# A change to a kernel

A Trainium2 kernel in raw Bass. Each change is traced through the code before it is run; then its result is given, and at the end why.

## The inputs

From the reference program:

~~~python
D_MODEL = 1024
BATCH = 1
SEQ = 512
DEPTH = 1
DEC_BATCH = 1
DEC_SEQ = 512
PAST_LEN = 128
MEM_LEN = 256
MLA_HEADS = 8
QK_NOPE_DIM = 64
QK_ROPE_DIM = 32
V_HEAD_DIM = 64
Q_LORA_RANK = 384
KV_LORA_RANK = 256
MLA_WIDTH = MLA_HEADS * V_HEAD_DIM
FNET_GROUPS = 4
FNET_GROUP_DIM = 128
FNET_WIDTH = FNET_GROUPS * FNET_GROUP_DIM
MIX_WIDTH = MLA_WIDTH + FNET_WIDTH
IN_WIDTH = Q_LORA_RANK + KV_LORA_RANK + QK_ROPE_DIM + FNET_WIDTH
XATTN_HEADS = 4
XATTN_HEAD_DIM = D_MODEL // XATTN_HEADS
D_FF = -(-8 * D_MODEL // (3 * 256)) * 256
ROPE_BASE = 10000.0
Q_BLOCK = 128
NORM_EPS = 1e-6
kernel_name = "hymba_mla_fnet_memory_encoder"
_drawn_inputs = setup_inputs
def setup_inputs(seed: int = 0) -> dict:
    key = jax.random.key(seed)
    ks = jax.random.split(key, 24)
    f32 = jnp.float32
    def w(k, shape, fan_in):
        return jax.random.normal(k, shape, f32) * (fan_in ** -0.5)
    def gain(k, shape):
        return 1.0 + 0.01 * jax.random.normal(k, shape, f32)
    L = DEPTH
    return {
        "x_prompt": jax.random.normal(ks[0], (BATCH, SEQ, D_MODEL), f32),
        "x_sample": jax.random.normal(ks[1], (DEC_BATCH, DEC_SEQ, D_MODEL), f32),
        "mem_prompt": jax.random.normal(ks[2], (BATCH, MEM_LEN, D_MODEL), f32),
        "mem_sample": jax.random.normal(ks[3], (DEC_BATCH, MEM_LEN, D_MODEL), f32),
        "ln_mix_g": gain(ks[4], (L, D_MODEL)),
        "w_in": w(ks[5], (L, D_MODEL, IN_WIDTH), D_MODEL),
        "q_norm_g": gain(ks[6], (L, Q_LORA_RANK)),
        "w_uq": w(ks[7], (L, Q_LORA_RANK, MLA_HEADS * (QK_NOPE_DIM + QK_ROPE_DIM)), Q_LORA_RANK),
        "kv_norm_g": gain(ks[8], (L, KV_LORA_RANK)),
        "w_ukv": w(ks[9], (L, KV_LORA_RANK, MLA_HEADS * (QK_NOPE_DIM + V_HEAD_DIM)), KV_LORA_RANK),
        "w_fnet": w(ks[10], (L, FNET_GROUPS, FNET_GROUP_DIM, FNET_GROUP_DIM), FNET_GROUP_DIM),
        "w_out": w(ks[11], (L, MIX_WIDTH, D_MODEL), MIX_WIDTH),
        "ln_x_g": gain(ks[12], (L, D_MODEL)),
        "mem_norm_g": gain(ks[13], (L, D_MODEL)),
        "w_xq": w(ks[14], (L, D_MODEL, D_MODEL), D_MODEL),
        "w_xkv": w(ks[15], (L, D_MODEL, 2 * D_MODEL), D_MODEL),
        "w_xo": w(ks[16], (L, D_MODEL, D_MODEL), D_MODEL),
        "ln_ffn_g": gain(ks[17], (L, D_MODEL)),
        "w_gate_up": w(ks[18], (L, D_MODEL, 2 * D_FF), D_MODEL),
        "w_down": w(ks[19], (L, D_FF, D_MODEL), D_FF),
        "final_norm_g": gain(ks[20], (D_MODEL,)),
    }
def setup_inputs(seed=0):
    import zlib
    import numpy as np
    out = dict(_drawn_inputs(seed))
    spreads = {}
    factors = {'ln_mix_g': 8.0,
     'q_norm_g': 8.0,
     'kv_norm_g': 8.0,
     'ln_x_g': 8.0,
     'mem_norm_g': 8.0,
     'ln_ffn_g': 8.0,
     'final_norm_g': 5.908}
    for name, (base, spread) in spreads.items():
        noise = np.random.default_rng([zlib.crc32(name.encode()), seed]).standard_normal(out[name].shape)
        drawn = base * np.exp(spread * noise) if base else spread * noise
        out[name] = __import__('jax').numpy.asarray(drawn.astype(out[name].dtype))
    for name, factor in factors.items():
        out[name] = (out[name] * factor).astype(out[name].dtype)
    return out
~~~

## The kernel

This version passes the check below. Parts that the changes do not touch are left out, as marked.

~~~python
from contextlib import ExitStack
import numpy as np
import concourse.bass as bass
from concourse import mybir
F32 = mybir.dt.float32
F32R = mybir.dt.float32r
ALU = mybir.AluOpType
ACT = mybir.ActivationFunctionType
AX = mybir.AxisListType
ds = bass.ds
P = 128
BANK = 512
BANKS = 8
# ... lines 14 to 16 left out
    def __init__(self, sem, per, bias=0):
        self.sem, self.per, self.bias = sem, per, bias
    def at(self, g, n):
        return self.bias + g * self.per + n
# ... lines 21 to 37 left out
def build(nc, x, mem, tables, ln_pair, w_in, q_norm_g, w_uq, kv_norm_g, w_ukv, w_fnet, w_out, ln_x_g,
          mem_norm_g, w_xq, w_xkv, w_xo, w_gate_up, w_down, final_norm_g, y):
    G, S, D = x.shape
    M = mem.shape[1]
    QR, KR = w_uq.shape[0], w_ukv.shape[0]
    FG, FD = w_fnet.shape[0], w_fnet.shape[1]
    FW = FG * FD
    ROPE = w_in.shape[1] - QR - KR - FW
    HALF = ROPE // 2
    HEADS = 8
    DQ = w_uq.shape[1] // HEADS
# ... lines 49 to 54 left out
    T = S // P
    MT = M // P
    KD = D // P
    ZW = QR + KR + ROPE
    ZP = ZW // 2
    CQ, CK = QR // P, KR // P
    QP = HEADS * DQ // 2
    PAIRS = HEADS // 2
# ... lines 63 to 65 left out
    assert (T, FG, DV, ROOT, KD) == (4, 4, 64, T, 8) and DKV == P and FD == P and CHUNKS % 2 == 1
    OUT_ROWS = [(k + PAIRS) % KD for k in range(KD)]
    tiles, pass_end = [], {}
# ... lines 69 to 82 stand in the diff
    for name, count, product in order:
        TEN[name] = tenancies
        tenancies += count
        if product:
            weight, nk, col, n = product
# ... lines 88 to 99 left out
    with ctx:
        nc_base = (nc.sbuf_base + 63) // 64 * 64
        K = 1024
        def at(name, kb, shape, dt=F32):
            return nc.alloc_sbuf_tensor_at(name, shape, dt, offset=nc_base + int(kb * K))
        def sem(name):
            return ctx.enter_context(nc.semaphore(name))
# ... lines 107 to 113 left out
        dft_hi = at("dft_hi", 70, [P, 2, 4, P], F32R)
        dft_lo = at("dft_lo", 74, [P, 2, 4, P], F32R)
        cw_hi = at("cw_hi", 78, [P, FG, 2, P], F32R)
        cw_lo = at("cw_lo", 82, [P, FG, 2, P], F32R)
        act_hi = at("act_hi", 86, [P, KD, S], F32R)
        act_lo = at("act_lo", 102, [P, KD, S], F32R)
        R = 118
        dft_raw = at("dft_raw", R + 77, [P, 2, 4, P])
        chan_raw = at("chan_raw", R + 81, [P, 2, P])
        fnet_raw = at("fnet_raw", R + 82, [P, FG, P])
# ... lines 124 to 144 stand in the diff
        k_st = at("k_st", R + 28.5, [P, T, DQ])
        q_st = at("q_st", R + 30, [P, T, DQ])
        v_st = at("v_st", R + 32, [P, 2, T, 2 * DV], F32R)
        qt_hi = at("qt_hi", R + 36, [P, 2, S], F32R)
        qt_lo = at("qt_lo", R + 40, [P, 2, S], F32R)
        kt_hi = at("kt_hi", R + 80, [P, 2, S], F32R)
        kt_lo = at("kt_lo", R + 84, [P, 2, S], F32R)
        prob = at("prob", R + 44, [P, 2, T, S])
# ... lines 153 to 160 left out
        qx_hi = at("qx_hi", R + 32, [P, KD, S], F32R)
# ... lines 162 to 165 left out
        h2_tok = at("h2_tok", R + 44, [P, 2, D])
        m_tok = at("m_tok", R + 64, [P, MT, D])
# ... lines 168 to 183 left out
        ps = ctx.enter_context(nc.psum_tensor("ps", [P, BANKS, BANK], F32))
# ... lines 185 to 188 left out
        rowmax = stats[:, 32:40]
# ... lines 190 to 196 left out
        psum_full = Count(sem("psum_full"), tenancies, 8)
        psum_free = Count(sem("psum_free"), tenancies, 1)
# ... lines 199 to 217 left out
        hi_done = Count(sem("hi_done"), 0)
# ... lines 219 to 223 left out
        fodd_hi = Count(sem("fodd_hi"), FG)
        f_ready = Count(sem("f_ready"), FG)
        c_normed = Count(sem("c_normed"), 2 * T)
        krot = Count(sem("krot"), 6)
        qrot = Count(sem("qrot"), 6 * 2)
        staged = Count(sem("staged"), 2 * HEADS)
# ... lines 230 to 262 left out
        xo_free = Count(sem("xo_free"), 2 * XH)
# ... lines 264 to 272 stand in the diff
        scale = float(DQ) ** -0.5
        xscale = float(XD) ** -0.5
        def wait_tile_used(eng, g, w):
            if w in pass_end:
                eng.wait_ge(psum_full.sem, psum_full.at(g, pass_end[w]))
# ... lines 278 to 282 left out
        def ffn_used(eng, r, m):
# ... lines 284 to 298 left out
            else:
                eng.wait_ge(psum_full.sem, psum_full.at(G, first + (16 if j == 9 else 24) + r * 48))
        def swiglu_parts(i, chunk0, ten0):
# ... lines 302 to 316 stand in the diff
        @block.sync
        def _(sp):
# ... lines 319 to 351 left out
            def load_ffn(n, slot, src, shape3):
                sp.wait_ge(w_ready.sem, w_ready.at(G, n - RING + 1))
                dst = w_raw[:, slot, :]
                if shape3:
                    dst = dst.rearrange("p (s f) -> p s f", s=2)
# ... lines 357 to 382 left out
        def _(pool):
            pool.sem_inc(w_ready.sem, w_ready.bias)
            pool.sem_inc(y_ready.sem, y_ready.bias)
            def sub(out, whole, hi):
                return nc.gpsimd.tensor_tensor(out, whole, hi.bitcast(F32), ALU.subtract)
            def weight_lo(g, w):
                n = tiles[w % NW].shape[1]
# ... lines 390 to 398 stand in the diff
            sub(dft_lo[:], dft_raw[:], dft_hi[:]).then_inc(dft_ready, 1)
            for w in range(RING):
# ... lines 401 to 408 stand in the diff
                cos, sin = rope[:, 0], rope[:, 1]
                for i, (u, v) in enumerate(((a, cos), (b, sin), (b, cos), (a, sin))):
                    nc.gpsimd.tensor_tensor(k_rot[:, i], u, v, ALU.mult).then_inc(krot.sem, 1)
# ... lines 412 to 427 left out
            def head_out(g, h, pair, j, staging):
# ... lines 429 to 433 left out
                    pool.wait_ge(vs_ready.sem, vs_ready.at(g, min(h + 2, HEADS)))
# ... lines 435 to 452 stand in the diff
                    for j in range(2):
# ... lines 454 to 486 left out
        def _(act):
            def copy(out, in_):
                return nc.scalar.activation(out, in_, ACT.Copy)
# ... lines 490 to 496 left out
            def weights_hi(g, name, start=0, stop=None):
                nk = next(p[1] for m, _, p in order if m == name)
                for w in range(W[name] + start, W[name] + (nk if stop is None else stop)):
                    wait_tile_used(act, g, w)
                    weight_hi(g, w + RING)
            def square(g, n, src, junk, col, width):
                if n is not None:
                    act.wait_ge(squares.sem, squares.at(g, n))
                return nc.scalar.activation(junk, src, ACT.Square, scale=float(width) ** -0.5,
                                            accum_out=mean_sq[:, col:col + 1]).then_inc(squares.sem, 1)
            def root(g, n, start, cols):
                act.wait_ge(squares.sem, squares.at(g, n))
                nc.scalar.activation(std[:, start:start + cols], mean_sq[:, start:start + cols], ACT.Sqrt,
                                     bias=eps[:, 0:1]).then_inc(stds.sem, 1)
            def hi_out(g, ten, out, in_):
                act.wait_ge(psum_full.sem, psum_full.at(g, ten + 1))
                copy(out, in_).then_inc(hi_done.sem, 1)
            def bank(ten, n=BANK):
                return ps[:, ten % BANKS, 0:n]
            def tile4(ten):
                return bank(ten).rearrange("p (a b) -> p a b", b=P)
            def transposed_hi(g, name, t, dst, i=None):
                for j in range(2):
                    ten = TEN[name] + (2 * t if i is None else 0) + j
                    hi_out(g, ten, dst[:, 4 * j:4 * j + 4, (t if i is None else i) * P:((t if i is None else i) + 1) * P],
                           tile4(ten))
            def head_qk(g, h, slot):
                for j, dst in enumerate((qt_hi, kt_hi)):
                    act.wait_ge(qk_full.sem, qk_full.at(g, 2 * h + j + 1))
                    copy(dst[0:DQ, slot, :], ps[0:DQ, QK_BANK[j], :]).then_inc(qk_hi.sem, 1)
            def head_value(g, h, slot):
                act.wait_ge(t_full.sem, t_full.at(g, 5 * h - 5))
                copy(v_st[:, slot, :, 0:DV], kv_tok[:, :, ds(h * DKV + NOPE, DV)]).then_inc(vs_hi.sem, 1)
            def head_exp(g, h, slot, tiles=range(T)):
# ... lines 531 to 537 stand in the diff
                act.wait_ge(t_full.sem, t_full.at(g, 5 * h + b + 1))
                copy(pt_hi[:, b, :], ps[:, TV_BANK + (5 * slot + b) % 2, :]).then_inc(pt_hi_done.sem, 1)
            def head_low(g, h, slot):
                act.wait_ge(t_full.sem, t_full.at(g, 5 * h + 5))
                copy(y_low[0:DV, :], ps[DV:2 * DV, TV_BANK + (5 * slot + 4) % 2, :]).then_inc(y_low_done.sem, 1)
# ... lines 543 to 572 left out
            copy(dft_hi[:], dft_raw[:]).then_inc(const_mid, 1)
            for t in range(T):
                act.dma_start(x_res[:, T + t, :], x[1, t * P:(t + 1) * P, :]).then_inc(x1_in, 16)
            with act.Fori(0, G) as g:
                for f in range(KD):
# ... lines 578 to 613 stand in the diff
                with act.Fori(0, LOOPED) as i:
# ... lines 615 to 620 left out
                weights_hi(g, "out0", 0, 4)
                act.wait_ge(mem_in, (g + 1) * (MT + 1) * 16)
                for t in range(MT):
# ... lines 624 to 632 stand in the diff
                    square(g, None, x_res[:, g * T + t, :], junk2[:, t, :], t, D)
                root(g, 3 * T + MT, 0, T)
                for i, name in enumerate(("xk0", "xk1", "xv0", "xv1")):
                    weights_hi(g, name)
                    for f in range(4 if i < 2 else MT):
                        ten = TEN[name] + f
                        if i < 2:
# ... lines 640 to 651 stand in the diff
                        c = (h % 2) * T + t
# ... lines 653 to 656 left out
                def x_prob_t(h):
                    for b in range(MT):
                        act.wait_ge(xt_full.sem, xt_full.at(g, MT * h + b + 1))
                        copy(xpt_hi[:, h % 2, b, :], ps[:, XT_BANK[b], :]).then_inc(xt_hi.sem, 1)
                def x_out(h):
# ... lines 662 to 668 stand in the diff
# ... lines 669 to 734 left out
        def _(dve):
# ... lines 736 to 739 left out
            def sub(out, whole, hi):
                return nc.vector.tensor_tensor(out, whole, hi.bitcast(F32), ALU.subtract)
            def bank(ten, n=BANK):
                return ps[:, ten % BANKS, 0:n]
# ... lines 744 to 755 left out
            def transposed_lo(g, name, t, dst_hi, dst_lo):
                for j in range(2):
                    ten = TEN[name] + j
                    o = (slice(None), slice(4 * j, 4 * j + 4), slice(t * P, (t + 1) * P))
                    lo_out(g, HI[name] + j, ten, dst_lo[o], tile4(ten), dst_hi[o])
# ... lines 761 to 768 left out
            def head_qk(g, h, slot):
                for j, (hi, lo) in enumerate(((qt_hi, qt_lo), (kt_hi, kt_lo))):
                    dve.wait_ge(qk_hi.sem, qk_hi.at(g, 2 * h + j + 1))
                    sub(lo[0:DQ, slot, :], ps[0:DQ, QK_BANK[j], :], hi[0:DQ, slot, :]).then_inc(qk_free.sem, 1)
            def head_max(g, h, slot, half):
# ... lines 774 to 780 stand in the diff
# ... lines 781 to 812 left out
            def rotate_queries(g, i):
                q = q_tok[:, :, i * QP:(i + 1) * QP].rearrange("p t (h d) -> p t h d", d=DQ)
                a, b = q[:, :, :, NOPE:NOPE + HALF], q[:, :, :, NOPE + HALF:DQ]
                cos, sin = (rope[:, j].unsqueeze(2).broadcast_to([P, T, HEADS // 2, HALF]) for j in range(2))
                dve.wait_ge(psum_free.sem, psum_free.at(g, TEN[f"q{i}"] + T))
                for j, (u, v) in enumerate(((a, cos), (b, sin), (b, cos), (a, sin))):
                    nc.vector.tensor_tensor(q_rot[:, j], u, v, ALU.mult).then_inc(qrot.sem, 1)
                dve.wait_ge(qrot.sem, qrot.at(g, 6 * i + 4))
                nc.vector.tensor_tensor(a, q_rot[:, 0], q_rot[:, 1], ALU.subtract).then_inc(qrot.sem, 1)
                nc.vector.tensor_tensor(b, q_rot[:, 2], q_rot[:, 3], ALU.add).then_inc(qrot.sem, 1)
                dve.wait_ge(qrot.sem, qrot.at(g, 6 * i + 6))
# ... lines 824 to 846 left out
            with dve.Fori(0, G) as g:
                def norm_x(g, t, dst, gain, ten_used):
                    if ten_used is not None:
                        dve.wait_ge(psum_full.sem, psum_full.at(g, ten_used))
                    normed(dst, x_res[:, g * T + t, :], t, gain).then_inc(h_ready.sem, 1)
                for f in range(KD):
                    ten = TEN["norm1"] + f
                    lo_out(g, HI["norm1"] + f, ten, act_lo[:, f, :], bank(ten), act_hi[:, f, :])
                for c in range(FG):
# ... lines 856 to 870 stand in the diff
                    if c >= 2:
                        dve.wait_ge(f_ready.sem, f_ready.at(g, c - 1))
                    cs, fo = tile4(ten + 1), f_odd[:, c % 2]
                    nc.vector.tensor_copy(o1[:], cs[:, 2:4, :]).then_inc(o1_copied.sem, 1)
                    dve.wait_ge(o1_copied.sem, o1_copied.at(g, c + 1))
                    nc.vector.tensor_tensor(fo[:, 0, :], cs[:, 0, :], o1[:, 1, :], ALU.subtract)
                    nc.vector.tensor_tensor(fo[:, 1, :], cs[:, 1, :], o1[:, 0, :], ALU.add)
                    nc.vector.tensor_tensor(fo[:, 2, :], cs[:, 0, :], o1[:, 1, :], ALU.add)
# ... lines 879 to 916 stand in the diff
# ... lines 917 to 930 left out
                        lo_out(g, HI["mem"] + 2 * t + j, ten, mt_lo[o], tile4(ten), mt_hi[o])
# ... lines 932 to 935 left out
                for i, name in enumerate(("xk0", "xk1", "xv0", "xv1")):
# ... lines 937 to 939 left out
                    for f in range(4 if i < 2 else MT):
                        ten = TEN[name] + f
                        if i < 2:
                            lo_out(g, HI[name] + f, ten, kx_lo[:, 4 * i + f, :], bank(ten, M), kx_hi[:, 4 * i + f, :])
# ... lines 944 to 954 stand in the diff
                        dve.wait_ge(xs_full.sem, xs_full.at(g, 2 * h + p + 1))
                        nc.vector.tensor_reduce(rowmax[:, (h % 2) * T + 2 * p:(h % 2) * T + 2 * p + 2],
                                                ps[:, XS_BANK[h % 2 * 2 + p], :].rearrange("p (a b) -> p a b", b=M),
                                                AX.X, ALU.max).then_inc(xmaxed.sem, 1)
                    dve.wait_ge(xmaxed.sem, xmaxed.at(g, 2 * h + 2))
                    nc.vector.tensor_scalar(negmax[:, o], rowmax[:, o], -xscale, None, ALU.mult).then_inc(xnegated.sem, 1)
# ... lines 961 to 969 left out
                def x_prob_t(h):
                    for b in range(MT):
                        dve.wait_ge(xt_hi.sem, xt_hi.at(g, MT * h + b + 1))
                        sub(xpt_lo[:, h % 2, b, :], ps[:, XT_BANK[b], :], xpt_hi[:, h % 2, b, :]).then_inc(xt_free.sem, 1)
                def x_out(h):
                    for d in range(2):
                        dve.wait_ge(xo_hi.sem, xo_hi.at(g, 2 * h + d + 1))
                        sub(act_lo[:, 2 * h + d, :], ps[:, XO_BANK[d], :], act_hi[:, 2 * h + d, :]).then_inc(xo_free.sem, 1)
# ... lines 978 to 983 stand in the diff
# ... lines 984 to 1035 left out
        def _(pe):
# ... lines 1037 to 1039 left out
            def three(out, s_hi, s_lo, m_hi, m_lo, start, stop):
                nc.tensor.matmul(out, s_hi, m_hi, start=start, stop=False)
                nc.tensor.matmul(out, s_hi, m_lo, start=False, stop=False)
                return nc.tensor.matmul(out, s_lo, m_hi, start=False, stop=stop)
            def bank(ten, n=BANK):
                return ps[:, ten % BANKS, 0:n]
            def claim(g, ten):
                pe.wait_ge(psum_free.sem, psum_free.at(g, max(ten - BANKS + 1, 0)))
            def by_tokens(g, name, s_hi, s_lo, count, rows=None, before=None):
                nk, n = next((p[1], p[3]) for m, _, p in order if m == name)
# ... lines 1050 to 1057 stand in the diff
                            claim(g, TEN[name] + t)
                        o = slice(t * P, (t + 1) * P)
                        r = rows[k] if rows else k
                        last = three(bank(TEN[name] + t, n), s_hi[:, r, o], s_lo[:, r, o], w_hi[:, s, 0:n],
                                     w_lo[:, s, 0:n], k == 0, k == nk - 1)
                        if k == nk - 1:
# ... lines 1064 to 1074 stand in the diff
                        if k == 0:
# ... lines 1076 to 1083 left out
            def transpose_tokens(g, ten0, h_count, src):
                pe.wait_ge(h_ready.sem, h_ready.at(g, h_count))
                for j in range(2):
                    claim(g, ten0 + j)
                    for i in range(4):
                        o = slice((4 * j + i) * P, (4 * j + i + 1) * P)
                        last = nc.tensor.transpose(ps[:, (ten0 + j) % BANKS, i * P:(i + 1) * P], src[:, o], ident[:])
                    last.then_inc(psum_full.sem, 1)
# ... lines 1092 to 1105 left out
            def head_transposes(g, h):
                pe.wait_ge(staged.sem, staged.at(g, 2 * h + 2))
                for j, src in enumerate((q_st, k_st)):
                    pe.wait_ge(qk_free.sem, qk_free.at(g, 2 * h + j - 1))
                    for t in range(T):
                        last = nc.tensor.transpose(ps[0:DQ, QK_BANK[j], t * P:(t + 1) * P], src[:, t, :], ident[:])
                    last.then_inc(qk_full.sem, 1)
            def head_scores(g, h, slot, half):
                pe.wait_ge(qk_free.sem, qk_free.at(g, 2 * h + 2))
# ... lines 1115 to 1121 stand in the diff
                pe.wait_ge(prob_ready.sem, prob_ready.at(g, T * h + T))
# ... lines 1123 to 1135 left out
                last.then_inc(t_full.sem, 1)
# ... lines 1137 to 1148 stand in the diff
                            last = three(ps[:, ten % BANKS, i * 2 * P:(i + 1) * 2 * P], v_hi[:, c, o], v_lo[:, c, o],
                                         cw_hi[:, c].rearrange("p a d -> p (a d)"),
                                         cw_lo[:, c].rearrange("p a d -> p (a d)"), True, True)
                        last.then_inc(psum_full.sem, 1)
# ... lines 1153 to 1172 stand in the diff
                    for t in range(T):
# ... lines 1174 to 1187 stand in the diff
                def head_slot(g, h, slot, scores=True, qk=True):
# ... lines 1189 to 1202 left out
                    head_slot(g, h, h % 2, scores=h + 1 < HEADS, qk=h + 2 < HEADS)
# ... lines 1204 to 1224 stand in the diff
                    for p in range(2):
# ... lines 1226 to 1241 left out
                def x_out(h):
                    pe.wait_ge(xt_free.sem, xt_free.at(g, MT * h + MT))
                    for d in range(2):
                        if h >= 1:
                            pe.wait_ge(xo_free.sem, xo_free.at(g, 2 * (h - 1) + d + 1))
                        o = slice(h * XD + d * P, h * XD + (d + 1) * P)
                        for b in range(MT):
# ... lines 1249 to 1256 stand in the diff
                        x_scores(h + 2)
                    x_out(h)
                pe.wait_ge(xexps.sem, xexps.at(g, T * XH))
# ... lines 1260 to 1266 stand in the diff
                    m = GU * b + k
                    s = m % RING
                    pe.wait_ge(w_ready.sem, w_ready.at(G, m + 1))
                    pe.wait_ge(psum_free.sem, psum_free.at(G, NORM3[b] + k + 1))
# ... lines 1271 to 1329 left out
def kernel(**inputs):
# ... lines 1331 to 1336 left out
    G, S, D = arrays["x"].shape
# ... lines 1338 to 1351 left out
~~~

## The check

Each version is built for the chip and then run in the instruction-level simulator with its race detector on. The run must end, and the outputs must be finite and agree with the reference within bounds. A version can fail by a data race, a semaphore race, a deadlock, NaN or inf, wrong values, a read of memory that it has not written, or a refusal by the build. The simulator fills memory that was never written with NaN and refuses most reads of bytes that still belong to an earlier tile.

## Change 1, to the kernel above

~~~diff
--- before.py
+++ after.py
@@ -69,14 +69,16 @@
     W = {}
     TEN = {}
     order = [("norm1", 2 * T, None), ("u", 4, (w_in, KD, ZW, BANK)),
-             ("z0", T, (w_in, KD, 0, ZP)), ("z1", T, (w_in, KD, ZP, ZP)),
-             ("fourier", 12, None), ("c", CQ + CK, None),
-             ("q0", T, (w_uq, CQ, 0, QP)), ("q1", T, (w_uq, CQ, QP, QP)),
+             ("chan01", 4, None), ("z0", T, (w_in, KD, 0, ZP)),
+             ("chan23", 4, None), ("z1", T, (w_in, KD, ZP, ZP)),
+             ("positions", FG, None), ("c", CQ + CK, None),
+             ("q0", T, (w_uq, CQ, 0, QP)),
              ("kv0", T, (w_ukv, CK, 0, BANK)), ("kv1", T, (w_ukv, CK, BANK, BANK)),
+             ("q1", T, (w_uq, CQ, QP, QP)),
              ("out0", T, (w_out, KD, 0, BANK)), ("mem", 2 * MT, None), ("out1", T, (w_out, KD, BANK, BANK)),
              ("xk0", 4, (w_xkv, KD, 0, BANK)), ("n2t0", 2, None), ("xk1", 4, (w_xkv, KD, BANK, BANK)),
-             ("n2t1", 2, None), ("xv0", MT, (w_xkv, KD, D, BANK)), ("n2t2", 2, None),
-             ("xv1", MT, (w_xkv, KD, D + BANK, BANK)), ("n2t3", 2, None),
+             ("n2t1", 2, None), ("xv0", MT, (w_xkv, KD, D, BANK)), ("n2t2", 2, None), ("n2t3", 2, None),
+             ("xv1", MT, (w_xkv, KD, D + BANK, BANK)),
              ("xq0", 4, (w_xq, KD, 0, BANK)), ("xq1", 4, (w_xq, KD, BANK, BANK)),
              ("xo0", T, (w_xo, KD, 0, BANK)), ("xo1", T, (w_xo, KD, BANK, BANK))]
     tenancies = 0
@@ -124,21 +126,21 @@
         junk1 = at("junk1", R + 0, [P, T, D])
         gain_n = at("gain_n", R + 32, [P, D])
         h_tok = at("h_tok", R + 40, [P, T, D])
-        c_junk = at("c_junk", R + 64, [P, QR])
+        c_junk = at("c_junk", R + 70, [P, QR])
         u_t = at("u_t", R + 0, [P, FG, S])
         v_f = at("v_f", R + 8, [P, FG, S])
         v_hi = at("v_hi", R + 16, [P, FG, S], F32R)
         v_lo = at("v_lo", R + 24, [P, FG, S], F32R)
-        f_hi = at("f_hi", R + 32, [P, 2, 4, 2, P], F32R)
-        f_lo = at("f_lo", R + 40, [P, 2, 4, 2, P], F32R)
-        f_odd = at("f_odd", R + 52, [P, 2, 4, P])
-        o1 = at("o1", R + 48, [P, 2, P])
-        u_odd = at("u_odd", R + 49, [P, S // 2])
+        f_hi = at("f_hi", R + 32, [P, FG, 4, 2, P], F32R)
+        f_lo = at("f_lo", R + 48, [P, FG, 4, 2, P], F32R)
+        f_odd = at("f_odd", R + 64, [P, 2, 4, P])
+        o1 = at("o1", R + 68, [P, 2, P])
+        u_odd = at("u_odd", R + 69, [P, S // 2])
         z = at("z", R + 76, [P, T, ZW])
         c_gain = at("c_gain", R + 86.5, [P, QR + KR])
         c_hi = at("c_hi", R + 30, [P, CQ + CK, S], F32R)
         c_lo = at("c_lo", R + 40, [P, CQ + CK, S], F32R)
-        k_rot = at("k_rot", R + 51, [P, 4, T, HALF])
+        k_rot = at("k_rot", R + 72, [P, 4, T, HALF])
         q_rot = at("q_rot", R + 56, [P, 4, T, HEADS // 2, HALF])
         q_tok = at("q_tok", R + 0, [P, T, HEADS * DQ])
         kv_tok = at("kv_tok", R + 12, [P, T, HEADS * DKV])
@@ -264,9 +266,9 @@
         out_sent = sem("out_sent")
         HI = {}
         n = 0
-        for name, count in (("norm1", 2 * T), ("fourier", 2 * FG), ("c", CQ + CK), ("mem", 2 * MT), ("xk0", 4),
-                            ("n2t0", 2), ("xk1", 4), ("n2t1", 2), ("xv0", MT), ("n2t2", 2), ("xv1", MT),
-                            ("n2t3", 2), ("xq0", 4), ("xq1", 4)):
+        for name, count in (("norm1", 2 * T), ("chan01", 2), ("chan23", 2), ("positions", FG), ("c", CQ + CK),
+                            ("mem", 2 * MT), ("xk0", 4), ("n2t0", 2), ("xk1", 4), ("n2t1", 2), ("xv0", MT),
+                            ("n2t2", 2), ("n2t3", 2), ("xv1", MT), ("xq0", 4), ("xq1", 4)):
             HI[name] = n
             n += count
         hi_done.per = n
@@ -302,15 +304,15 @@
             if chunk0:
                 return FIRST[i // 2] + 2 * (i % 2), i % 2, i // 2
             return ten0 + 2 * i, i // G, i % G
-        FA = [0, 2, 5, 8]
-        FB = [4, 7, 10, 11]
+        FA = [TEN["chan01"], TEN["chan01"] + 2, TEN["chan23"], TEN["chan23"] + 2]
+        FB = [TEN["positions"] + c for c in range(FG)]
         XS_BANK = [(TEN["xo0"] + i) % BANKS for i in range(4)]
         XT_BANK = [(TEN["xo0"] + i) % BANKS for i in (4, 5)]
         XO_BANK = [(TEN["xo0"] + i) % BANKS for i in (6, 7)]
         QK_BANK = (0, 7)
-        TV_BANK = 1
-        S_BANK = 3
-        assert TEN["out0"] % BANKS == 5
+        S_BANK = (5, 6, 1, 2)
+        TV_BANK = 3
+        assert TEN["out0"] % BANKS == TEN["kv1"] % BANKS == TEN["xq0"] % BANKS == TEN["xo0"] % BANKS == 5
         LOOPED = (HEADS - 4) // 2
         K1 = [0, 2, 1, 3]
         block = ctx.enter_context(nc.Block())
@@ -390,9 +392,9 @@
                 s = w % RING
                 pool.wait_ge(w_hi_done.sem, w_hi_done.at(g, w + 1))
                 sub(w_lo[:, s, 0:n], w_raw[:, s, 0:n], w_hi[:, s, 0:n]).then_inc(w_ready.sem, 1)
-            def weights_lo(g, name):
+            def weights_lo(g, name, start=0, stop=None):
                 nk = next(p[1] for m, _, p in order if m == name)
-                for w in range(W[name], W[name] + nk):
+                for w in range(W[name] + start, W[name] + (nk if stop is None else stop)):
                     weight_lo(g, w + RING)
             pool.wait_ge(eps_set, 1)
             pool.wait_ge(const_mid, 1)
@@ -401,8 +403,8 @@
                 weight_lo(0, w)
             def odd_lo(g, c):
                 pool.wait_ge(fodd_hi.sem, fodd_hi.at(g, c + 1))
-                sub(f_lo[:, c % 2, 2:4].rearrange("p k r c -> p (k r) c"), f_odd[:, c % 2],
-                    f_hi[:, c % 2, 2:4].rearrange("p k r c -> p (k r) c")).then_inc(f_ready.sem, 1)
+                sub(f_lo[:, c, 2:4].rearrange("p k r c -> p (k r) c"), f_odd[:, c % 2],
+                    f_hi[:, c, 2:4].rearrange("p k r c -> p (k r) c")).then_inc(f_ready.sem, 1)
             def rotate_key(g):
                 pool.wait_ge(psum_free.sem, psum_free.at(g, TEN["z1"] + T))
                 a, b = z[:, :, QR + KR:QR + KR + HALF], z[:, :, QR + KR + HALF:ZW]
@@ -435,18 +437,24 @@
                 sub(act_lo[o, pair, :], y_sum[o, :], act_hi[o, pair, :]).then_inc(y_ready.sem, 1)
                 pool.wait_ge(y_ready.sem, y_ready.at(g, h + 1))
             with pool.Fori(0, G) as g:
-                for name in ("u", "z0", "z1"):
-                    weights_lo(g, name)
-                for c in range(FG):
-                    odd_lo(g, c)
+                weights_lo(g, "u")
+                for i in range(2):
+                    weights_lo(g, f"z{i}", 0, 4)
+                    odd_lo(g, 2 * i)
+                    weights_lo(g, f"z{i}", 4, 6)
+                    odd_lo(g, 2 * i + 1)
+                    weights_lo(g, f"z{i}", 6, 8)
                 rotate_key(g)
-                for name in ("q0", "q1", "kv0", "kv1"):
-                    weights_lo(g, name)
-                pool.wait_ge(psum_free.sem, psum_free.at(g, TEN["kv1"] + T))
+                weights_lo(g, "q0")
+                weights_lo(g, "kv0")
+                pool.wait_ge(psum_free.sem, psum_free.at(g, TEN["kv0"] + T))
                 stage(g, 0)
+                weights_lo(g, "kv1")
                 value_lo(g, 0, 0)
+                weights_lo(g, "q1")
                 stage(g, 1)
                 stage(g, 2)
+                pool.wait_ge(qrot.sem, qrot.at(g, 12))
                 stage(g, 3)
                 value_lo(g, 1, 1)
                 with pool.Fori(0, LOOPED) as i:
@@ -531,7 +539,7 @@
                 for t in tiles:
                     if t % 2 == 0:
                         act.wait_ge(negated.sem, negated.at(g, 2 * h + t // 2 + 1))
-                    nc.scalar.activation(prob[:, slot, t, :], ps[:, S_BANK + t, :], ACT.Exp,
+                    nc.scalar.activation(prob[:, slot, t, :], ps[:, S_BANK[t], :], ACT.Exp,
                                          bias=negmax[:, slot * T + t:slot * T + t + 1], scale=scale,
                                          accum_out=rowsum[:, slot * T + t:slot * T + t + 1]).then_inc(exps.sem, 1)
             def head_prob_t(g, h, slot, b):
@@ -578,36 +586,41 @@
                     hi_out(g, TEN["norm1"] + f, act_hi[:, f, :], bank(TEN["norm1"] + f))
                 weights_hi(g, "u")
                 for c in range(FG):
-                    weights_hi(g, "z0", 2 * c, 2 * c + 1)
                     act.wait_ge(v_ready_f.sem, v_ready_f.at(g, c + 1))
                     copy(v_hi[:, c, :], v_f[:, c, :]).then_inc(v_hi_done.sem, 1)
-                    weights_hi(g, "z0", 2 * c + 1, 2 * c + 2)
-                weights_hi(g, "z1")
+                    weights_hi(g, "z0", c, c + 1)
                 def fourier_in(c):
-                    ten = TEN["fourier"] + FA[c]
-                    hi_out(g, ten, f_hi[:, c % 2, 0:2].rearrange("p k r c -> p (k r c)"), bank(ten))
+                    ten = FA[c]
+                    hi_out(g, ten, f_hi[:, c, 0:2].rearrange("p k r c -> p (k r c)"), bank(ten))
                     act.wait_ge(psum_free.sem, psum_free.at(g, ten + 2))
-                    copy(f_hi[:, c % 2, 2:4].rearrange("p k r c -> p (k r) c"), f_odd[:, c % 2]).then_inc(fodd_hi.sem, 1)
+                    copy(f_hi[:, c, 2:4].rearrange("p k r c -> p (k r) c"), f_odd[:, c % 2]).then_inc(fodd_hi.sem, 1)
                 def fourier_out(c):
-                    ten = TEN["fourier"] + FB[c]
+                    ten = FB[c]
                     hi_out(g, ten, act_hi[:, 4 + c, :].rearrange("p (n k) -> p k n", k=ROOT),
                            tile4(ten))
+                for i in range(2):
+                    if i == 1:
+                        weights_hi(g, "z1", 0, 4)
+                    fourier_in(2 * i)
+                    weights_hi(g, f"z{i}", 4, 6)
+                    fourier_in(2 * i + 1)
+                    weights_hi(g, f"z{i}", 6, 8)
+                act.wait_ge(psum_free.sem, psum_free.at(g, TEN["z1"] + T))
+                for t in range(T):
+                    square(g, 2 * t, z[:, t, 0:QR], c_junk[:, 0:QR], t, QR)
+                    square(g, 2 * t + 1, z[:, t, QR:QR + KR], c_junk[:, 0:KR], T + t, KR)
+                root(g, 2 * T, 0, 2 * T)
                 for c in range(FG):
-                    fourier_in(c)
-                    square(g, 2 * c, z[:, c, 0:QR], c_junk[:, 0:QR], c, QR)
-                    square(g, 2 * c + 1, z[:, c, QR:QR + KR], c_junk[:, 0:KR], T + c, KR)
-                    if c == FG - 1:
-                        root(g, 2 * T, 0, 2 * T)
-                    if c >= 1:
-                        fourier_out(c - 1)
-                fourier_out(FG - 1)
+                    fourier_out(c)
                 for f in range(CQ + CK):
                     hi_out(g, TEN["c"] + f, c_hi[:, f, :], bank(TEN["c"] + f))
-                for name in ("q0", "q1", "kv0", "kv1"):
+                for name in ("q0", "kv0", "kv1"):
                     weights_hi(g, name)
-                act.wait_ge(psum_free.sem, psum_free.at(g, TEN["kv1"] + T))
+                act.wait_ge(psum_free.sem, psum_free.at(g, TEN["kv0"] + T))
                 head_value(g, 0, 0)
+                weights_hi(g, "q1", 0, CK)
                 head_qk(g, 0, 0)
+                weights_hi(g, "q1", CK, CQ)
                 head_qk(g, 1, 1)
                 head_exp(g, 0, 0)
                 head_slot(g, 0, 0, 0, first=True)
@@ -624,9 +637,10 @@
                     square(g, None, m_tok[:, t, :], junk2[:, t, :], t, D)
                 root(g, 2 * T + MT, 0, MT)
                 weights_hi(g, "out0", 4, KD)
+                weights_hi(g, "out1", 0, 2)
                 for t in range(MT):
                     transposed_hi(g, "mem", t, mt_hi)
-                weights_hi(g, "out1")
+                weights_hi(g, "out1", 2, KD)
                 act.wait_ge(psum_free.sem, psum_free.at(g, TEN["out1"] + T))
                 copy(stats[:, 25:26], eps)
                 for t in range(T):
@@ -640,12 +654,11 @@
                             hi_out(g, ten, kx_hi[:, 4 * i + f, :], bank(ten, M))
                         else:
                             hi_out(g, ten, vx_hi[:, f, (i - 2) * BANK:(i - 1) * BANK], bank(ten))
-                    transposed_hi(g, f"n2t{i}", i, act_hi, i)
-                for i in range(2):
-                    weights_hi(g, f"xq{i}")
-                    for f in range(4):
-                        ten = TEN[f"xq{i}"] + f
-                        hi_out(g, ten, qx_hi[:, 4 * i + f, :], bank(ten))
+                    for t in ((i,), (i,), (2, 3), ())[i]:
+                        transposed_hi(g, f"n2t{t}", t, act_hi, t)
+                weights_hi(g, "xq0")
+                for f in range(4):
+                    hi_out(g, TEN["xq0"] + f, qx_hi[:, f, :], bank(TEN["xq0"] + f))
                 def x_exp(h):
                     act.wait_ge(xnegated.sem, xnegated.at(g, h + 1))
                     for t in range(T):
@@ -662,7 +675,11 @@
                     for d in range(2):
                         act.wait_ge(xo_full.sem, xo_full.at(g, 2 * h + d + 1))
                         copy(act_hi[:, 2 * h + d, :], ps[:, XO_BANK[d], :]).then_inc(xo_hi.sem, 1)
+                weights_hi(g, "xq1", 0, 4)
                 x_exp(0)
+                weights_hi(g, "xq1", 4, KD)
+                for f in range(4):
+                    hi_out(g, TEN["xq1"] + f, qx_hi[:, 4 + f, :], bank(TEN["xq1"] + f))
                 for h in range(XH):
                     x_prob_t(h)
                     if h >= 1:
@@ -774,7 +791,7 @@
                 o = slice(slot * T + 2 * half, slot * T + 2 * half + 2)
                 for t in range(2 * half, 2 * half + 2):
                     dve.wait_ge(s_full.sem, s_full.at(g, T * h + t + 1))
-                    nc.vector.reduce_max(rowmax[:, slot * T + t:slot * T + t + 1], ps[:, S_BANK + t, :],
+                    nc.vector.reduce_max(rowmax[:, slot * T + t:slot * T + t + 1], ps[:, S_BANK[t], :],
                                          AX.X).then_inc(maxed.sem, 1)
                 dve.wait_ge(maxed.sem, maxed.at(g, T * h + 2 * half + 2))
                 nc.vector.tensor_scalar(negmax[:, o], rowmax[:, o], -scale, None, ALU.mult).then_inc(negated.sem, 1)
@@ -856,15 +873,10 @@
                     butterflies(g, c)
                 for c in range(FG):
                     butterflies_lo(g, c)
-                for i in range(2):
-                    for t in range(T):
-                        ten = TEN[f"z{i}"] + t
-                        dve.wait_ge(psum_full.sem, psum_full.at(g, ten + 1))
-                        nc.vector.tensor_copy(z[:, t, i * ZP:(i + 1) * ZP], bank(ten, ZP)).then_inc(psum_free.sem, 1)
                 def fourier_in(c):
-                    ten = TEN["fourier"] + FA[c]
-                    o = (slice(None), c % 2, slice(0, 2))
-                    dve.wait_ge(hi_done.sem, hi_done.at(g, HI["fourier"] + (0 if c == 0 else 2 * c - 1) + 1))
+                    ten = FA[c]
+                    o = (slice(None), c, slice(0, 2))
+                    dve.wait_ge(hi_done.sem, hi_done.at(g, HI["chan01"] + c + 1))
                     sub(f_lo[o].rearrange("p k r c -> p (k r c)"), bank(ten),
                         f_hi[o].rearrange("p k r c -> p (k r c)")).then_inc(psum_free.sem, 1)
                     dve.wait_ge(psum_full.sem, psum_full.at(g, ten + 2))
@@ -879,38 +891,44 @@
                     nc.vector.tensor_tensor(fo[:, 3, :], cs[:, 1, :], o1[:, 0, :],
                                             ALU.subtract).then_inc(psum_free.sem, 1)
                 def fourier_out(c):
-                    ten = TEN["fourier"] + FB[c]
-                    n = HI["fourier"] + (2 * c + 2 if c < FG - 1 else 2 * c + 1)
+                    ten = FB[c]
+                    n = HI["positions"] + c
                     lo_out(g, n, ten, act_lo[:, 4 + c, :].rearrange("p (n k) -> p k n", k=ROOT), tile4(ten),
                            act_hi[:, 4 + c, :].rearrange("p (n k) -> p k n", k=ROOT))
-                for c in range(FG):
-                    fourier_in(c)
-                    if c >= 1:
-                        fourier_out(c - 1)
+                for i in range(2):
+                    fourier_in(2 * i)
+                    fourier_in(2 * i + 1)
+                    for t in range(T):
+                        ten = TEN[f"z{i}"] + t
+                        dve.wait_ge(psum_full.sem, psum_full.at(g, ten + 1))
+                        nc.vector.tensor_copy(z[:, t, i * ZP:(i + 1) * ZP], bank(ten, ZP)).then_inc(psum_free.sem, 1)
+                fourier_out(0)
+                fourier_out(1)
                 dve.wait_ge(cgain_in, (g + 1) * 32)
                 invert(g, 0, 2 * T)
                 for t in range(T):
                     a, b = z[:, t, 0:QR], z[:, t, QR:QR + KR]
                     normed(a, a, t, c_gain[:, 0:QR]).then_inc(c_normed.sem, 1)
                     normed(b, b, T + t, c_gain[:, QR:QR + KR]).then_inc(c_normed.sem, 1)
-                fourier_out(FG - 1)
+                fourier_out(2)
+                fourier_out(3)
                 for f in range(CQ + CK):
                     lo_out(g, HI["c"] + f, TEN["c"] + f, c_lo[:, f, :], bank(TEN["c"] + f), c_hi[:, f, :])
-                for i in range(2):
+                def latents_out(name, dst, i, n):
                     for t in range(T):
-                        ten = TEN[f"q{i}"] + t
+                        ten = TEN[name] + t
                         dve.wait_ge(psum_full.sem, psum_full.at(g, ten + 1))
-                        nc.vector.tensor_copy(q_tok[:, t, i * QP:(i + 1) * QP], bank(ten, QP)).then_inc(psum_free.sem, 1)
-                    rotate_queries(g, i)
-                for i in range(2):
-                    for t in range(T):
-                        ten = TEN[f"kv{i}"] + t
-                        dve.wait_ge(psum_full.sem, psum_full.at(g, ten + 1))
-                        nc.vector.tensor_copy(kv_tok[:, t, i * BANK:(i + 1) * BANK], bank(ten)).then_inc(psum_free.sem, 1)
+                        nc.vector.tensor_copy(dst[:, t, i * n:(i + 1) * n], bank(ten, n)).then_inc(psum_free.sem, 1)
+                latents_out("q0", q_tok, 0, QP)
+                rotate_queries(g, 0)
+                latents_out("kv0", kv_tok, 0, BANK)
+                latents_out("kv1", kv_tok, 1, BANK)
                 head_qk(g, 0, 0)
+                latents_out("q1", q_tok, 1, QP)
                 head_max(g, 0, 0, 0)
                 head_max(g, 0, 0, 1)
                 head_qk(g, 1, 1)
+                rotate_queries(g, 1)
                 head_normalise(g, 0, 0)
                 head_slot(g, 0, 0, first=True)
                 with dve.Fori(0, LOOPED) as i:
@@ -944,11 +962,13 @@
                         else:
                             o = (slice(None), f, slice((i - 2) * BANK, (i - 1) * BANK))
                             lo_out(g, HI[name] + f, ten, vx_lo[o], bank(ten), vx_hi[o])
-                    transposed_lo(g, f"n2t{i}", i, act_hi, act_lo)
-                for i in range(2):
+                    for t in ((i,), (i,), (2, 3), ())[i]:
+                        transposed_lo(g, f"n2t{t}", t, act_hi, act_lo)
+                def x_queries(i):
                     for f in range(4):
                         ten = TEN[f"xq{i}"] + f
                         lo_out(g, HI[f"xq{i}"] + f, ten, qx_lo[:, 4 * i + f, :], bank(ten), qx_hi[:, 4 * i + f, :])
+                x_queries(0)
                 def x_scores(h):
                     o = slice((h % 2) * T, (h % 2) * T + T)
                     for p in range(2):
@@ -978,6 +998,7 @@
                 x_scores(0)
                 x_scores(1)
                 x_normalise(0)
+                x_queries(1)
                 for h in range(XH):
                     x_prob_t(h)
                     if h >= 1:
@@ -1050,8 +1071,8 @@
                 for k in range(nk):
                     w = W[name] + k
                     s = w % RING
-                    if before and k == before[0]:
-                        before[1]()
+                    if before and k in before:
+                        before[k]()
                     pe.wait_ge(w_ready.sem, w_ready.at(g, w + 1))
                     for t in range(count):
                         if k == 0:
@@ -1064,11 +1085,13 @@
                             last.then_inc(psum_full.sem, 1)
                     if k < nk - 1:
                         last.then_inc(w_used.sem, 1)
-            def by_features(g, name, m_hi, m_lo, n, split=None):
+            def by_features(g, name, m_hi, m_lo, n, split=None, before=None):
                 for k in range(KD):
                     w = W[name] + k
                     s = w % RING
                     pe.wait_ge(w_ready.sem, w_ready.at(g, w + 1))
+                    if before and k in before:
+                        before[k]()
                     if split is not None:
                         pe.wait_ge(psum_free.sem, psum_free.at(g, split + k + 1))
                     for f in range(4):
@@ -1115,7 +1138,7 @@
                 for t in range(2 * half, 2 * half + 2):
                     pe.wait_ge(exps.sem, exps.at(g, T * (h - 1) + t + 1))
                     o = slice(t * P, (t + 1) * P)
-                    three(ps[:, S_BANK + t, :], qt_hi[0:DQ, slot, o], qt_lo[0:DQ, slot, o],
+                    three(ps[:, S_BANK[t], :], qt_hi[0:DQ, slot, o], qt_lo[0:DQ, slot, o],
                           kt_hi[0:DQ, slot, :], kt_lo[0:DQ, slot, :],
                           True, True).then_inc(s_full.sem, 1)
             def head_probs(g, h, slot, half):
@@ -1137,12 +1160,10 @@
             with pe.Fori(0, G) as g:
                 transpose_features(g, TEN["norm1"], 0, h_tok)
                 by_features(g, "u", act_hi, act_lo, S, split=TEN["norm1"])
-                by_tokens(g, "z0", act_hi, act_lo, T)
-                by_tokens(g, "z1", act_hi, act_lo, T)
                 def fourier_channels(c):
                     pe.wait_ge(v_ready.sem, v_ready.at(g, c + 1))
                     for b in range(2):
-                        ten = TEN["fourier"] + FA[c] + b
+                        ten = FA[c] + b
                         claim(g, ten)
                         for i in range(2):
                             o = slice((2 * b + i) * P, (2 * b + i + 1) * P)
@@ -1153,20 +1174,21 @@
                 def fourier_positions(c):
                     pe.wait_ge(dft_ready, 1)
                     pe.wait_ge(f_ready.sem, f_ready.at(g, c + 1))
-                    ten = TEN["fourier"] + FB[c]
+                    ten = FB[c]
                     claim(g, ten)
-                    pe.wait_ge(psum_free.sem, psum_free.at(g, TEN["fourier"] + FA[c] + 1))
+                    pe.wait_ge(psum_free.sem, psum_free.at(g, FA[c] + 1))
                     for k in range(ROOT):
                         for a in range(2):
-                            last = three(ps[:, ten % BANKS, K1[k] * P:(K1[k] + 1) * P], f_hi[:, c % 2, k, a, :],
-                                         f_lo[:, c % 2, k, a, :], dft_hi[:, a, k, :], dft_lo[:, a, k, :],
+                            last = three(ps[:, ten % BANKS, K1[k] * P:(K1[k] + 1) * P], f_hi[:, c, k, a, :],
+                                         f_lo[:, c, k, a, :], dft_hi[:, a, k, :], dft_lo[:, a, k, :],
                                          a == 0, a == 1)
                     last.then_inc(psum_full.sem, 1)
+                by_tokens(g, "z0", act_hi, act_lo, T, before={3: lambda: fourier_channels(0),
+                                                              5: lambda: fourier_channels(1)})
+                by_tokens(g, "z1", act_hi, act_lo, T, before={3: lambda: fourier_channels(2),
+                                                              5: lambda: fourier_channels(3)})
                 for c in range(FG):
-                    fourier_channels(c)
-                    if c >= 1:
-                        fourier_positions(c - 1)
-                fourier_positions(FG - 1)
+                    fourier_positions(c)
                 pe.wait_ge(c_normed.sem, c_normed.at(g, 2 * T))
                 for f in range(CQ + CK):
                     claim(g, TEN["c"] + f)
@@ -1174,14 +1196,18 @@
                         last = nc.tensor.transpose(ps[:, (TEN["c"] + f) % BANKS, t * P:(t + 1) * P],
                                                    z[:, t, f * P:(f + 1) * P], ident[:])
                     last.then_inc(psum_full.sem, 1)
-                pe.wait_ge(psum_free.sem, psum_free.at(g, TEN["c"] + CQ + CK))
-                for i in range(2):
-                    by_tokens(g, f"q{i}", c_hi, c_lo, T)
-                for i in range(2):
-                    by_tokens(g, f"kv{i}", c_hi[:, CQ:CQ + CK, :], c_lo[:, CQ:CQ + CK, :], T)
-                pe.wait_ge(psum_free.sem, psum_free.at(g, TEN["kv1"] + T))
-                head_transposes(g, 0)
+                def split(f):
+                    return lambda: pe.wait_ge(psum_free.sem, psum_free.at(g, TEN["c"] + f + 1))
+                def head_0():
+                    pe.wait_ge(psum_free.sem, psum_free.at(g, TEN["kv1"] + T))
+                    head_transposes(g, 0)
+                by_tokens(g, "q0", c_hi, c_lo, T, before={f: split(f) for f in range(CQ)})
+                by_tokens(g, "kv0", c_hi[:, CQ:CQ + CK, :], c_lo[:, CQ:CQ + CK, :], T,
+                          before={f: split(CQ + f) for f in range(CK)})
+                by_tokens(g, "kv1", c_hi[:, CQ:CQ + CK, :], c_lo[:, CQ:CQ + CK, :], T)
+                by_tokens(g, "q1", c_hi, c_lo, T, before={CQ - 1: head_0})
                 head_scores(g, 0, 0, 0)
+                pe.wait_ge(psum_free.sem, psum_free.at(g, TEN["q1"] + T))
                 head_scores(g, 0, 0, 1)
                 head_transposes(g, 1)
                 head_scores(g, 1, 1, 0)
@@ -1204,21 +1230,21 @@
                 def heads_done():
                     pe.wait_ge(t_free.sem, t_free.at(g, 5 * HEADS))
                     pe.wait_ge(y_ready.sem, y_ready.at(g, HEADS))
-                by_tokens(g, "out0", act_hi, act_lo, T, OUT_ROWS, before=(PAIRS, heads_done))
-                for t in range(MT):
-                    transpose_tokens(g, TEN["mem"] + 2 * t, t + 1, m_tok[:, t, :])
-                by_tokens(g, "out1", act_hi, act_lo, T, OUT_ROWS)
+                by_tokens(g, "out0", act_hi, act_lo, T, OUT_ROWS, before={PAIRS: heads_done})
+                def memory():
+                    for t in range(MT):
+                        transpose_tokens(g, TEN["mem"] + 2 * t, t + 1, m_tok[:, t, :])
+                by_tokens(g, "out1", act_hi, act_lo, T, OUT_ROWS, before={2: memory})
                 pe.wait_ge(psum_free.sem, psum_free.at(g, TEN["mem"] + 2 * MT))
                 for i, name in enumerate(("xk0", "xk1", "xv0", "xv1")):
                     if i < 2:
                         by_features(g, name, mt_hi, mt_lo, M)
                     else:
                         by_tokens(g, name, mt_hi, mt_lo, MT)
-                    transpose_tokens(g, TEN[f"n2t{i}"], MT + i + 1, h2_tok[:, i % 2, :])
+                    for t in ((i,), (i,), (2, 3), ())[i]:
+                        transpose_tokens(g, TEN[f"n2t{t}"], MT + t + 1, h2_tok[:, t % 2, :])
                 pe.wait_ge(psum_free.sem, psum_free.at(g, TEN["n2t3"] + 2))
-                for i in range(2):
-                    by_features(g, f"xq{i}", act_hi, act_lo, S)
-                pe.wait_ge(psum_free.sem, psum_free.at(g, TEN["xq1"] + 4))
+                by_features(g, "xq0", act_hi, act_lo, S)
                 def x_scores(h):
                     if h >= 2:
                         pe.wait_ge(xexps.sem, xexps.at(g, T * (h - 1)))
@@ -1249,8 +1275,12 @@
                             last = three(ps[:, XO_BANK[d], :], vx_hi[:, b, o], vx_lo[:, b, o], xpt_hi[:, h % 2, b, :],
                                          xpt_lo[:, h % 2, b, :], b == 0, b == MT - 1)
                         last.then_inc(xo_full.sem, 1)
-                x_scores(0)
-                x_scores(1)
+                def first_scores():
+                    pe.wait_ge(psum_free.sem, psum_free.at(g, TEN["xq0"] + 4))
+                    x_scores(0)
+                    x_scores(1)
+                by_features(g, "xq1", act_hi, act_lo, S, before={4: first_scores})
+                pe.wait_ge(psum_free.sem, psum_free.at(g, TEN["xq1"] + 4))
                 for h in range(XH):
                     x_prob_t(h)
                     if h + 2 < XH:
@@ -1260,7 +1290,7 @@
                 pe.wait_ge(xo_free.sem, xo_free.at(g, 2 * (XH - 1)))
                 def heads_out():
                     pe.wait_ge(xo_free.sem, xo_free.at(g, 2 * XH))
-                by_tokens(g, "xo0", act_hi, act_lo, T, before=(KD - 2, heads_out))
+                by_tokens(g, "xo0", act_hi, act_lo, T, before={KD - 2: heads_out})
                 by_tokens(g, "xo1", act_hi, act_lo, T)
             def first_chunk(b):
                 for k in range(GU):
~~~

### Trace

1. The hunks, in order.
 - `order`: "fourier" becomes "chan01", "chan23" and "positions"; q1 moves after kv1, xv1 after n2t3.
 - SBUF: `f_hi`, `f_lo` grow to FG slots; `c_junk`, `f_odd`, `o1`, `u_odd`, `k_rot` move.
 - `HI`, `FA`, `FB`, `S_BANK` (5,6,1,2), `TV_BANK` 3, and an assertion.
 - Pool: `weights_lo` ranges, `f_lo[:, c]`, `odd_lo` placement, `stage`/`value_lo` placement.
 - ACT: `S_BANK[t]`, interleaved Fourier and weights, `head_value` moved to kv0's drain, out1, n2t, xq1 order.
 - DVE: `S_BANK[t]`, z drained between Fourier channels, `latents_out`, late `rotate_queries(g, 1)`, `x_queries`.
 - PE: `before` becomes a dict, `by_features` gains it; Fourier in z0/z1, `head_0` in q1, memory in out1, `first_scores` in xq1.

2. Tenancies, with CQ = 3 and CK = 2: norm1 0–7, u 8–11, chan01 12–15, z0 16–19, chan23 20–23, z1 24–27, positions 28–31, c 32–36, q0 37–40, kv0 41–44, kv1 45–48, q1 49–52, out0 53–56, mem 57–60, out1 61–64, xk0 65–68, n2t0 69–70, xk1 71–74, n2t1 75–76, xv0 77–78, n2t2 79–80, n2t3 81–82, xv1 83–84, xq0 85–88, xq1 89–92, xo0 93–96. kv1, out0, xq0 and xo0 give 45, 53, 85, 93, all 5 modulo 8. The assertion holds.

3. Does each count rise in tenancy order? PE on z0: k=3 completes 12 and 13, k=5 completes 14 and 15, k=7 completes 16–19. DVE drains `fourier_in(0)`, `fourier_in(1)`, then z0. z1 repeats this with 20–27. Claims: chan01's tenancy 12 needs psum_free 5; z0's 16 needs 9; z1's 24 needs 17; positions' 28 needs 21. Each awaits earlier work. `hi_done` goes norm1 0–7, channels 8–11, positions 12–15, and `HI["chan01"] + c + 1` matches c=0..3. Closed.

4. Can the Fourier interleave lock? ACT runs `weights_hi(g, "z0", c, c + 1)` after each v copy. At c=3 it awaits z0 tile 3, which PE uses after `fourier_channels(0)`; that needs v_ready 1, and v_hi slot 0 was copied at c=0. Then ACT `fourier_in(0)` needs tenancies 12 and 13, already issued. Tile 5 follows `fourier_channels(1)`. Pool's `odd_lo` calls sit at the same split points (4, 6, 8). No cycle.

5. New SBUF extents, relative to R: f_hi is 4·4·2·128·4 = 16 KiB, 32–48; f_lo 48–64; f_odd 64–68; o1 68–69; u_odd 69–70; c_junk 70–71.5; k_rot 72–73; z 76–86.5. These do not meet each other. h_tok (40–56) is dead once norm1 is transposed. m_tok (64–72) now also shares f_odd; the load's wait is left out, so nothing is concluded there.

6. f_odd keeps two slots: DVE at c=2 awaits `f_ready.at(g, 1)`, Pool's finished read of slot 0; c=3 awaits 2. Closed by `dve.wait_ge(f_ready.sem, f_ready.at(g, c - 1))`.

7. c_hi occupies 30–40: tile 0 30–32, tile 1 32–34, tile 2 34–36, tiles 3 and 4 36–40. c_lo is 40–50. c_hi overwrites v_lo's tail and f_hi; ACT's `hi_out` for c waits on psum_full past positions, so those matmuls have ended. The overwriting at the start of this phase is ordered.

8. Now its end. PE order is q0 (tiles 0–2), kv0 (3, 4), kv1 (3, 4), q1 (tiles 0–2 again). So c_hi tiles 0, 1 and 2 stay live until q1. Which head buffers lie over them? `q_st = at("q_st", R + 30, [P, T, DQ])` is 4·96·4 = 1536 bytes, 30–31.5, over tile 0. `v_st = at("v_st", R + 32, [P, 2, T, 2 * DV], F32R)` has 2 KiB per slot; slot 0 is 32–34, exactly tile 1. Neither address changed.

9. Is the v_st write ordered after q1's read of tile 1? ACT, after `weights_hi` of kv1:
 `act.wait_ge(psum_free.sem, psum_free.at(g, TEN["kv0"] + T))`, a threshold of 45, then `head_value(g, 0, 0)`. Its printed body waits only `t_full.at(g, 5 * h - 5)`, which is -5 relative to this iteration, a count from the past. It then copies into `v_st[:, 0, :, 0:DV]`. For t=0 that covers floats 0–63 of tile 1; for t=1, floats 128–191.
 PE in q1 at k=1 uses `s_hi[:, 1, o]` with o = 0–127, then 128–255, and so on: the same bytes. The ACT copy follows `weights_hi(g, "kv1")` at the latest, which concerns kv1 tiles, and precedes `weights_hi(g, "q1", 0, CK)`, the first thing on ACT that awaits use of q1's tiles. So no wait orders the copy after q1's k=1 matmuls, nor does any make q1 await the copy.

10. Could another edge save it? q1's claim for tenancy 52 asks for psum_free 45, the same event that releases the copy; both proceed from it. `head_0` sits at `CQ - 1`, after k=1, so its staging wait does not order the k=1 read against the write. DVE drains kv1 before q1, but ACT awaits only kv0's threshold. Before the change, the wait was kv1 + T with q1 earlier in PE order, so all c reads were over. Moving q1 past kv1 removed that cover. The two accesses are unordered.

11. The q_st write has the same shape: Pool awaits psum_free 45, then `stage(g, 0)`, ahead of `weights_lo(g, "kv1")` and `weights_lo(g, "q1")`. q1's k=0 reads tile 0 after kv1. The body of `stage` is left out, so this is likely rather than shown; step 9 does not need it.

12. By contrast qt_lo slot 0 (40–42) over c_lo tile 0 is ordered: it follows qk_full from `head_0`, after q1's k=0, and the Trainium skill's TensorE page says matmuls complete in program order. qt_hi slot 0 (36–38) lies on tile 3, dead after kv1.

13. Late `rotate_queries(g, 1)`: q_rot is 56–60, inside prob slot 1 (52–60). ACT writes that slot only after head 1's `negated`, which DVE raises after the rotation; the rotation ends on qrot 12. Stages 0–2 use heads 0–2 from q0 and kv0. Closed.

14. Banks: q1 takes 1–4, head 0's transposes 0 and 7, its first scores 5 and 6 after kv1's drain; the second half (1, 2) awaits q1 + T. out0 takes 5, 6, 7, 0 after head_probs' `prob_ready` wait; mem takes 1–4 inside out1 after `heads_done`. No collision.

15. Cross attention: xq1 takes banks 1–4 while scores take 5, 6, 7, 0 after xq0's drain. Heads 0 and 1 need features 0–3, which xq0 makes. ACT's `x_exp(0)` falls between xq1 tiles 3 and 4, matching PE's k=4; DVE reaches `x_queries(1)` after `x_normalise(0)`. No cycle is seen.

16. Weighing: no deadlock or build fault appears in the printed lines before the heads. The unordered ACT write of v_st slot 0 against q1's reads of c_hi tile 1 exists on every schedule as a missing order, probably joined by q_st over tile 0. The race detector is expected to meet this in the first iteration, ahead of any wrong value at the output.

Verdict before the run: it fails with a data race (chance of passing: 5 in 100).

### Result

The version failed with a data race.

~~~text
RaceCondition: Single-core race (core 0)
READ(c_hi_80) without proper synchronization with prior op WRITE(q_st_87) which is Pool instruction #53, but this READ is only synchronized with Pool instructions through #48.
Prior Instruction I-1098 :  PL TensorCopy out=[dt.float32@q_st_87_set:[[384, 128], [1, 384]]] in=[dt.float32@q_tok_84_set:[[3072, 128], [768, 4], [1, 96]]]  update:S[staged]++1
Current Instruction I-5996 :  PE Matmult wait:S[psum_free]>=R[PE_tmp_5993] out=[dt.float32@ps_set+512:[[4096, 128], [1, 384]]] in=[dt.float32r@w_hi_50_set+512:[[3072, 128], [1, 384]], dt.float32r@c_hi_80_set:[[2560, 128], [1, 128]]] start_tensor_calc=True stop_tensor_calc=False tile_size=(128, 128) tile_position=(0, 0) 
~~~

## Trying a fix

Step 11 found this collision, and step 9 its twin. The write is Pool's `q_st` copy from `stage`. The read is q1's first matmul: `ps_set+512` is bank 1, tenancy 49, and `c_hi` has no offset, so tile 0. Moving `c_hi` above both staging buffers, with `c_lo` behind, cures both.

~~~diff
--- before.py
+++ after.py
@@ -139,6 +139,6 @@
         z = at("z", R + 76, [P, T, ZW])
         c_gain = at("c_gain", R + 86.5, [P, QR + KR])
-        c_hi = at("c_hi", R + 30, [P, CQ + CK, S], F32R)
-        c_lo = at("c_lo", R + 40, [P, CQ + CK, S], F32R)
+        c_hi = at("c_hi", R + 34, [P, CQ + CK, S], F32R)
+        c_lo = at("c_lo", R + 44, [P, CQ + CK, S], F32R)
         k_rot = at("k_rot", R + 72, [P, 4, T, HALF])
         q_rot = at("q_rot", R + 56, [P, 4, T, HEADS // 2, HALF])
~~~

`c_hi` takes 34–44 and `c_lo` 44–54, clear of `q_st`, `v_st` slot 0 and `q_rot`. `qt_hi` slot 0 now covers tile 1, whose last read precedes `head_0`; `qt_lo` slot 0 covers tile 3, dead after kv1. `v_st` slot 1 and `prob` come after q1. The overwritten `f_hi` and `f_lo` are finished by then. The risks are left-out buffers or waits, `m_tok` against `f_odd`, and a fault hidden in later phases; passing is more likely than not. Chance of passing: 75 in 100.

The patched version passed the check.

The run confirms that the moved latents close the named race and that no second fault shows; it was not run on a chip. The patch cures the fault with no added wait and gives up no part of the change. The cause's "above both staging buffers" is false of `v_st`: tile 0 at R + 34 to 36 is its slot 1, and the order after q1 keeps that safe. `c_lo`'s move was not tested alone.

## Why change 1 failed

The rule is in the Trainium skill's page "Trainium Architecture — The Big Picture": engines run in parallel and are ordered only through semaphores. Before the change, q1 preceded kv0 and kv1 in TensorE order, so the wait for `TEN["kv1"] + T` covered every latent read. A chip would be harmed too: q1 could multiply staged queries instead of normalised latents (not run).

The trace in hindsight. The forecast was right. Steps 8 to 11 decided it: q1 keeps `c_hi` live while head buffers over it are written. Step 9 put the ACT write of `v_st` over tile 1 first; that second race is real on the printed waits, though the message names only the pair of step 11. The patched version lacks it, as `v_st` slot 0 no longer meets `c_hi`. The body of `stage` was left out, so step 11 was marked likely; the message settles it. Step 4 errs in one detail, on which nothing turns: the `odd_lo` calls sit at tiles 4 and 6 only, and none follows tile 8's split. Step 5's doubt about `m_tok` over `f_odd` rests on left-out lines; the patched version keeps that overlap and passed.

To carry over. When a matmul group is moved later in the TensorE order, list the SBUF tiles it reads and check every buffer overlaying them for a writer whose wait was released by an earlier group.
